# A change to a kernel

A Trainium2 kernel in Tile. Each change is traced through the code before it is run; then its result is given, and at the end why.

## The inputs

From the reference program:

~~~python
D_MODEL = 2048
BATCH = 1
SEQ = 512
DEPTH = 1
DEC_BATCH = 1
DEC_SEQ = 64
PAST_LEN = 512
CHUNK = 64
N_HEADS = 8
HEAD_DIM = 128
ATTN_W = N_HEADS * HEAD_DIM
CONV_GROUPS = 8
CONV_CH = D_MODEL - ATTN_W
CONV_WIDTH = 3
IN_COLS = 3 * ATTN_W + 3 * CONV_CH
D_FF = ((8 * D_MODEL + 3 * 256 - 1) // (3 * 256)) * 256
QBLOCK = 128
EPS = 1e-6
kernel_name = "stick_breaking_shortconv_hybrid_stream_step"
_drawn_inputs = setup_inputs
def setup_inputs(seed: int = 0) -> dict:
    key = jax.random.key(seed)
    ks = jax.random.split(key, 20)
    f32 = jnp.float32
    nrm = lambda k, shape, s: jax.random.normal(k, shape, f32) * s
    return {
        "x_prompt": nrm(ks[0], (BATCH, SEQ, D_MODEL), 1.0),
        "x_sample": nrm(ks[1], (DEC_BATCH, DEC_SEQ, D_MODEL), 1.0),
        "cache_k": nrm(ks[2], (DEPTH, DEC_BATCH, PAST_LEN, N_HEADS, HEAD_DIM), 1.0),
        "cache_v": nrm(ks[3], (DEPTH, DEC_BATCH, PAST_LEN, N_HEADS, HEAD_DIM), 1.0),
        "state_conv": nrm(ks[4], (DEPTH, DEC_BATCH, CONV_WIDTH - 1, CONV_CH), 1.0),
        "g_norm1": 1.0 + nrm(ks[5], (DEPTH, D_MODEL), 0.01),
        "w_in": nrm(ks[6], (DEPTH, D_MODEL, IN_COLS), D_MODEL ** -0.5),
        "g_q": 1.0 + nrm(ks[7], (DEPTH, HEAD_DIM), 0.01),
        "g_k": 1.0 + nrm(ks[8], (DEPTH, HEAD_DIM), 0.01),
        "conv_w": nrm(ks[9], (DEPTH, CONV_WIDTH, CONV_CH), CONV_WIDTH ** -0.5),
        "g_attn_out": 1.0 + nrm(ks[10], (DEPTH, ATTN_W), 0.01),
        "g_conv_out": 1.0 + nrm(ks[11], (DEPTH, CONV_CH), 0.01),
        "w_out": nrm(ks[12], (DEPTH, D_MODEL, D_MODEL), D_MODEL ** -0.5),
        "g_norm2": 1.0 + nrm(ks[13], (DEPTH, D_MODEL), 0.01),
        "w_gate": nrm(ks[14], (DEPTH, D_MODEL, D_FF), D_MODEL ** -0.5),
        "w_up": nrm(ks[15], (DEPTH, D_MODEL, D_FF), D_MODEL ** -0.5),
        "w_down": nrm(ks[16], (DEPTH, D_FF, D_MODEL), D_FF ** -0.5),
    }
def setup_inputs(seed=0):
    import zlib
    import numpy as np
    out = dict(_drawn_inputs(seed))
    spreads = {}
    factors = {'g_norm1': 3.739,
     'g_q': 8.0,
     'g_k': 5.404,
     'g_attn_out': 47.129,
     'g_conv_out': 43.536,
     'g_norm2': 31.593,
     'state_conv': 3.977}
    for name, (base, spread) in spreads.items():
        noise = np.random.default_rng([zlib.crc32(name.encode()), seed]).standard_normal(out[name].shape)
        drawn = base * np.exp(spread * noise) if base else spread * noise
        out[name] = __import__('jax').numpy.asarray(drawn.astype(out[name].dtype))
    for name, factor in factors.items():
        out[name] = (out[name] * factor).astype(out[name].dtype)
    return out
~~~

## The kernel

This version passes the check below.

~~~python
import heapq
import math
from contextlib import ExitStack
import concourse.bass as bass
import concourse.tile as tile
from concourse import mybir
from concourse.masks import make_identity
from concourse._compat import with_exitstack
F32 = mybir.dt.float32
F32R = mybir.dt.float32r
AF = mybir.ActivationFunctionType
ALU = mybir.AluOpType
PSUM = bass.MemoryType.PSUM
P = 128
TP = 512
TS = 64
T = TP + TS
HALF = T // 2
HALVES = ((0, HALF), (HALF, T))
D = 2048
KD = D // P
NH = 8
AW = NH * P
NG = 8
CW = NG * P
FF = 5632
NFF = FF // P
CH = 4
EPS = 1e-6
NEG = -1.0e30
QB = TP // P
class Pipeline:
    def __init__(self):
        self.now, self.seq, self.heap = 0, 0, []
    def spawn(self, gen, delay=0):
        self.seq += 1
        heapq.heappush(self.heap, (self.now + delay, self.seq, gen))
    def run_due(self):
        while self.heap and self.heap[0][0] <= self.now:
            gen = heapq.heappop(self.heap)[2]
            try:
                self.spawn(gen, next(gen))
            except StopIteration:
                pass
    def tick(self):
        self.now += 1
        self.run_due()
    def flush(self):
        while self.heap:
            self.now = max(self.now, self.heap[0][0])
            self.run_due()
@with_exitstack
def tile_hybrid_stream_step(
    ctx: ExitStack,
    tc: tile.TileContext,
    x_prompt, x_sample, cache_k, cache_v, state_conv, g_norm1, w_in, g_q, g_k, conv_w,
    g_attn_out, g_conv_out, w_out, g_norm2, w_gate, w_up, w_down,
    y_prompt, y_sample, k_prompt, v_prompt, conv_prompt, k_sample, v_sample, conv_sample,
):
    nc = tc.nc
    mm = nc.tensor.matmul
    xp, xs = x_prompt[0], x_sample[0]
    ck, cv = cache_k[0, 0], cache_v[0, 0]
    w_in, w_out, w_gate, w_up, w_down = w_in[0], w_out[0], w_gate[0], w_up[0], w_down[0]
    yp, ys = y_prompt[0], y_sample[0]
    kp, vp, ks, vs = k_prompt[0, 0], v_prompt[0, 0], k_sample[0, 0], v_sample[0, 0]
    ctx.enter_context(tc.manual_schedule(engines={mybir.EngineType.PE}))
    nc.scalar.preload_act_table_set("natural_log_exp_and_others")
    const = ctx.enter_context(tc.tile_pool(name="const", bufs=1, side="left"))
    wpool = ctx.enter_context(tc.tile_pool(name="wpool", bufs=2, side="left"))
    rpool = ctx.enter_context(tc.tile_pool(name="rpool", bufs=1, side="left"))
    tmp = ctx.enter_context(tc.tile_pool(name="tmp", bufs=2, side="left"))
    xt_dram = tc.dram_tile([KD, P, T], F32, name="xt_dram")
    ps_pj = ctx.enter_context(tc.tile_pool(name="ps_pj", bufs=3, space=PSUM))
    specs = []
    def col_chunk(w, col):
        specs.append((w[:, col : col + P].rearrange("(k p) c -> p k c", p=P), KD, P))
    for h in range(NH):
        for j in range(3):
            col_chunk(w_in, j * AW + h * P)
    for g in range(NG):
        for j in (1, 2, 0):
            col_chunk(w_in, 3 * AW + j * CW + g * P)
    for half in range(2):
        for c in range(D // 256):
            specs.append((w_out[half * AW : (half + 1) * AW, c * 256 : (c + 1) * 256]
                          .rearrange("(k p) c -> p k c", p=P), NH, 256))
    def down_specs(c):
        for d in range(D // 512):
            specs.append((w_down[c * CH * P : (c + 1) * CH * P, d * 512 : (d + 1) * 512]
                          .rearrange("(k p) c -> p k c", p=P), CH, 512))
    NCHK = NFF // CH
    ff_order = []
    for c in range(NCHK):
        for j in range(CH):
            ff_order.append(("gu", c * CH + j))
            if j == 0 and c > 0:
                ff_order.append(("down", c - 1))
    ff_order.append(("down", NCHK - 1))
    for kind, i in ff_order:
        if kind == "gu":
            col_chunk(w_gate, i * P)
            col_chunk(w_up, i * P)
        else:
            down_specs(i)
    ready = []
    def weight_tiles(i):
        src, nk, ncol = specs[i]
        raw = wpool.tile([P, 2048], F32, tag="raw", name=f"raw{i}")
        hi = wpool.tile([P, 2048], F32R, tag="whi", name=f"whi{i}")
        lo = wpool.tile([P, 2048], F32R, tag="wlo", name=f"wlo{i}")
        ready.append((hi.rearrange("p (k c) -> p k c", k=nk), lo.rearrange("p (k c) -> p k c", k=nk)))
        return raw, hi, lo, raw.rearrange("p (k c) -> p k c", k=nk), src
    def weight_parts(raw, hi, lo, a, b, lo_eng):
        nc.scalar.copy(out=hi[:, a:b], in_=raw[:, a:b])
        lo_eng.tensor_tensor(out=lo[:, a:b], in0=raw[:, a:b], in1=hi[:, a:b].bitcast(F32), op=ALU.subtract)
    def emit_weight(i):
        raw, hi, lo, raw3, src = weight_tiles(i)
        nc.sync.dma_start(out=raw3, in_=src)
        for a in (0, 1024):
            weight_parts(raw, hi, lo, a, a + 1024, nc.vector)
    pos = [0]
    def next_weight():
        i = pos[0]
        pos[0] += 1
        while len(ready) < min(i + 2, len(specs)):
            emit_weight(len(ready))
        out = ready[i]
        ready[i] = None
        return out
    pipe = Pipeline()
    def step(ps, whi, wlo, csl, xhi, xlo, k, nk, a, b):
        for n, (w_, x_) in enumerate(((whi, xhi), (wlo, xhi), (whi, xlo))):
            mm(ps, w_[:, k, csl], x_[:, k, a:b], start=(k == 0 and n == 0), stop=(k == nk - 1 and n == 2))
    def product(ps, whi, wlo, csl, xhi, xlo, nk, a, b):
        for k in range(nk):
            step(ps, whi, wlo, csl, xhi, xlo, k, nk, a, b)
            pipe.tick()
    def split(hi, lo, src, lo_eng=None):
        nc.scalar.copy(out=hi, in_=src)
        (lo_eng or nc.vector).tensor_tensor(out=lo, in0=src, in1=hi.bitcast(F32), op=ALU.subtract)
    ident = const.tile([P, P], F32, name="ident")
    make_identity(nc, ident)
    onef = const.tile([P, P], F32, name="onef")
    nc.vector.memset(onef, 1.0)
    oner = const.tile([P, P], F32R, name="oner")
    nc.vector.tensor_copy(oner, onef)
    neg1r = const.tile([P, P], F32R, name="neg1r")
    nc.vector.tensor_scalar(out=neg1r, in0=onef, scalar1=-1.0, scalar2=None, op0=ALU.mult)
    neg1f = const.tile([P, P], F32, name="neg1f")
    nc.vector.memset(neg1f, -1.0)
    trif = const.tile([P, P], F32, name="trif")
    nc.gpsimd.affine_select(out=trif, in_=neg1f, compare_op=ALU.is_ge, fill=0.0, base=0,
                            pattern=[[-1, P]], channel_multiplier=1)
    trir = const.tile([P, P], F32R, name="trir")
    nc.vector.tensor_copy(trir, trif)
    m01 = const.tile([P, P], F32, name="m01")
    nc.gpsimd.affine_select(out=m01, in_=onef, compare_op=ALU.is_ge, fill=0.0, base=-1,
                            pattern=[[1, P]], channel_multiplier=-1)
    mneg = const.tile([P, P], F32, name="mneg")
    nc.vector.tensor_scalar(out=mneg, in0=m01, scalar1=-NEG, scalar2=NEG, op0=ALU.mult, op1=ALU.add)
    s01 = const.tile([P, TS], F32, name="s01")
    nc.gpsimd.affine_select(out=s01, in_=onef[:, :TS], compare_op=ALU.is_ge, fill=0.0, base=TS - 1,
                            pattern=[[1, TS]], channel_multiplier=-1)
    nc.gpsimd.memset(s01[:TS, :], 0.0)
    sneg = const.tile([P, TS], F32, name="sneg")
    nc.vector.tensor_scalar(out=sneg, in0=s01, scalar1=-NEG, scalar2=NEG, op0=ALU.mult, op1=ALU.add)
    ps_z = tc.alloc_tile_pool(name="ps_z", bufs=1, space=PSUM)
    def misc(name):
        return ps_z.tile([P, 512], F32, tag="misc", name=name, bufs=2)
    rows = {}
    def load_vectors():
        r0 = 0
        for name, ap, n in (("gq", g_q[0], 1), ("gk", g_k[0], 1),
                            ("ga", g_attn_out[0], NH), ("gc", g_conv_out[0], NG),
                            ("cw", conv_w[0].rearrange("w d -> (w d)"), 3 * NG),
                            ("st", state_conv[0, 0].rearrange("w d -> (w d)"), 2 * NG), ("g2", g_norm2[0], KD)):
            rows[name] = r0
            nc.sync.dma_start(out=vraw[r0 : r0 + n, :], in_=ap.rearrange("(r c) -> r c", c=P))
            r0 += n
    g1c = const.tile([P, KD], F32, name="g1c")
    vec = const.tile([P, P], F32, name="vec")
    gqs = const.tile([P, 1], F32, name="gqs")
    def turn_vectors():
        ps = misc("ps_vec")
        nc.tensor.transpose(ps[:, :P], vraw, ident)
        nc.vector.tensor_copy(vec, ps[:, :P])
        nc.vector.tensor_scalar(out=gqs, in0=vec[:, rows["gq"] : rows["gq"] + 1], scalar1=1.0 / math.sqrt(P),
                                scalar2=None, op0=ALU.mult)
    epst = const.tile([P, 5], F32, name="epst")
    nc.vector.memset(epst, EPS)
    nhalf = const.tile([P, 5], F32, name="nhalf")
    nc.vector.memset(nhalf, -0.5)
    def col(name, i=0):
        return vec[:, rows[name] + i : rows[name] + i + 1]
    xpool = tc.alloc_tile_pool(name="xpool", bufs=1, side="right")
    xhi = xpool.tile([P, KD, T], F32R, name="xhi")
    xlo = xpool.tile([P, KD, T], F32R, name="xlo")
    apool = tc.alloc_tile_pool(name="apool", bufs=1, side="left")
    o_attn = apool.tile([P, NH, T], F32, name="o_attn")
    hpool = tc.alloc_tile_pool(name="hpool", bufs=1, side="left")
    vraw = hpool.tile([P, P], F32, name="vraw")
    nc.vector.memset(vraw, 0.0)
    g1raw = hpool.tile([KD, P], F32, name="g1raw")
    R1 = rpool.tile([P, T], F32, tag="R", name="R1", bufs=2)
    XCH = ((0, 1), (1, 2), (2, 4), (4, 6), (6, 8), (8, 12), (12, 16))
    SCH = ((0, 4), (4, 8), (8, 16))
    ssx = rpool.tile([P, 5, len(XCH)], F32, name="ssx")
    nc.vector.memset(ssx, 1.0)
    nc.vector.memset(ssx[:, 4, :], 0.0)
    nc.vector.memset(ssx[TS:, 4, :], 1.0)
    xin, xsn = {}, {}
    def load_x(c):
        k0, k1 = XCH[c]
        xin[c] = hpool.tile([P, 4, (k1 - k0) * P], F32, name=f"xin{c}")
        nc.sync.dma_start(out=xin[c], in_=xp[:, k0 * P : k1 * P].rearrange("(i p) c -> p i c", p=P))
    def load_s(c):
        k0, k1 = SCH[c]
        xsn[c] = hpool.tile([TS, (k1 - k0) * P], F32, name=f"xsn{c}")
        nc.sync.dma_start(out=xsn[c], in_=xs[:, k0 * P : k1 * P])
    def turn_samples(c):
        k0, k1 = SCH[c]
        pss = misc(f"psx_s{c}")
        for k in range(k1 - k0):
            nc.tensor.transpose(pss[:, k * TS : (k + 1) * TS], xsn[c][:, k * P : (k + 1) * P], ident[:TS, :TS])
        return pss
    def turn_x(kt, c, k, sc, pss):
        psx = ps_z.tile([P, 512], F32, tag=f"z{kt % 3}", name=f"psx{kt}")
        for i in range(4):
            nc.tensor.transpose(psx[:, i * P : (i + 1) * P], xin[c][:, i, k * P : (k + 1) * P], ident)
        if kt < NH:
            st = o_attn[:, kt, :]
        elif kt < KD - 1:
            st = hpool.tile([P, T], F32, tag="st", name=f"st{kt}", bufs=7)
        else:
            st = rpool.tile([P, T], F32, tag="R", name=f"st{kt}", bufs=2)
        nc.scalar.copy(out=st[:, :TP], in_=psx)
        ks_ = kt - SCH[sc][0]
        nc.scalar.copy(out=st[:, TP:], in_=pss[:, ks_ * TS : (ks_ + 1) * TS])
        stores.append((kt, st))
        nc.vector.tensor_scalar(out=xhi[:, kt, :], in0=st, scalar1=g1c[:, kt : kt + 1], scalar2=None, op0=ALU.mult)
        nc.vector.scalar_tensor_tensor(out=xlo[:, kt, :], in0=st, scalar=g1c[:, kt : kt + 1],
                                       in1=xhi[:, kt, :].bitcast(F32), op0=ALU.mult, op1=ALU.subtract)
    squares = [(c, i) for c in range(len(XCH)) for i in range(4)] + [(c, 4) for c in range(len(SCH))]
    def square(c, i):
        src = xin[c][:, i, :] if i < 4 else xsn[c]
        r = src.shape[0]
        nc.scalar.activation(out=src, in_=src, func=AF.Square, accum_out=ssx[:r, i, c : c + 1])
    LAG = 3
    stores = []
    with tc.manual_schedule(engines={mybir.EngineType.Activation, mybir.EngineType.DVE, mybir.EngineType.SP}):
        raw, hi, lo, raw3, src = weight_tiles(0)
        w0h, w0l = ready[0]
        def load_w0(q):
            nc.sync.dma_start(out=raw3[:, 4 * q : 4 * q + 4, :], in_=src[:, 4 * q : 4 * q + 4, :])
        load_x(0)
        load_s(0)
        nc.sync.dma_start(out=g1raw, in_=g_norm1[0].rearrange("(r c) -> r c", c=P))
        load_x(1)
        load_w0(0)
        load_x(2)
        load_x(3)
        load_s(1)
        load_w0(1)
        load_x(4)
        load_s(2)
        load_x(5)
        load_w0(2)
        load_x(6)
        load_w0(3)
        w1 = weight_tiles(1)
        nc.sync.dma_start(out=w1[3], in_=w1[4])
        q0ps = [ps_pj.tile([P, HALF], F32, tag="pj", name="pj") for _ in HALVES]
        for kt in range(KD + LAG):
            if kt == 14:
                load_vectors()
            if kt == KD - 1:
                for kt_, st in stores:
                    nc.sync.dma_start(out=xt_dram[kt_], in_=st)
                stores.clear()
            for sc, (k0, k1) in enumerate(SCH):
                if kt == k0:
                    pss, psc = turn_samples(sc), sc
            if kt == 0:
                psg = misc("ps_g1")
                nc.tensor.transpose(psg[:, :KD], g1raw, ident[:KD, :KD])
                nc.vector.tensor_copy(out=g1c, in_=psg[:, :KD])
            for c, (k0, k1) in enumerate(XCH):
                if k0 <= kt < k1:
                    turn_x(kt, c, kt - k0, psc, pss)
            if kt in (0, 4, 8, 12):
                weight_parts(raw, hi, lo, kt * P, (kt + 4) * P, nc.gpsimd)
            if kt in (15, 16):
                weight_parts(*w1[:3], (kt - 15) * 1024, (kt - 14) * 1024, nc.gpsimd)
            if kt >= 4 and squares and XCH[squares[0][0]][1] <= kt:
                square(*squares.pop(0))
            if kt >= LAG:
                for ps, (a, b) in zip(q0ps, HALVES):
                    step(ps, w0h, w0l, slice(0, P), xhi, xlo, kt - LAG, KD, a, b)
        pos[0] = 1
        while squares:
            square(*squares.pop(0))
        nc.sync.dma_start(out=xt_dram[KD - 1], in_=stores[0][1])
        turn_vectors()
        ssr = rpool.tile([P, 5], F32, name="ssr")
        nc.vector.reduce_sum(out=ssr, in_=ssx, axis=mybir.AxisListType.X)
        nc.vector.tensor_scalar(out=ssr, in0=ssr, scalar1=1.0 / D, scalar2=EPS, op0=ALU.mult, op1=ALU.add)
        rst = rpool.tile([P, 5], F32, name="rst")
        nc.gpsimd.tensor_tensor(out=rst, in0=ssr, in1=nhalf, op=ALU.pow)
    def row_scale():
        psr = misc("ps_r1")
        psr2 = misc("ps_r1s")
        for i in range(5):
            n = P if i < 4 else TS
            dst = psr[:, i * P : (i + 1) * P] if i < 4 else psr2[:, :TS]
            mm(dst, onef[:n, :], dg[:n, i, :n], start=True, stop=True)
        nc.vector.tensor_copy(R1[:, :TP], psr)
        nc.vector.tensor_copy(R1[:, TP:], psr2[:, :TS])
    hpool.release()
    def rsqrt_mean(dst, src, n, width):
        ms = tmp.tile([P, HALF], F32, tag="ms", name="ms", bufs=1)[:, :width]
        y = tmp.tile([P, HALF], F32, tag="y", name="y")[:, :width]
        t = tmp.tile([P, HALF], F32, tag="t", name="t", bufs=1)[:, :width]
        nc.vector.tensor_scalar(out=ms, in0=src, scalar1=1.0 / n, scalar2=EPS, op0=ALU.mult, op1=ALU.add)
        nc.scalar.activation(out=y, in_=ms, func=AF.Ln)
        nc.scalar.activation(out=y, in_=y, func=AF.Exp, scale=-0.5)
        nc.vector.tensor_tensor(out=t, in0=y, in1=y, op=ALU.mult)
        nc.vector.scalar_tensor_tensor(out=t, in0=t, scalar=-0.5, in1=ms, op0=ALU.mult, op1=ALU.mult)
        nc.vector.scalar_tensor_tensor(out=dst, in0=t, scalar=1.5, in1=y, op0=ALU.add, op1=ALU.mult)
    def channel_sums(src_hi, src_lo, a, b, name):
        ps = misc(name)[:, : b - a]
        mm(ps, oner, src_hi, start=True, stop=False)
        mm(ps, oner, src_lo, start=False, stop=True)
        return ps
    UW = T + 4
    cpool = tc.alloc_tile_pool(name="cpool", bufs=1, side="left")
    t1 = tc.alloc_tile_pool(name="t1", bufs=1, side="left")
    dg = t1.tile([P, 5, P], F32, tag="vtok", name="dg")
    for i in range(5):
        n = P if i < 4 else TS
        nc.vector.tensor_scalar(out=dg[:n, i, :n], in0=ident[:n, :n], scalar1=rst[:n, i : i + 1], scalar2=None,
                                op0=ALU.mult)
    def project(evac, banks=(None, None), defer=None):
        whi, wlo = next_weight()
        for bank, (a, b) in zip(banks, HALVES):
            if bank:
                ps = ps_z.tile([P, 512], F32, tag=bank, name="pjz")[:, :HALF]
            else:
                ps = ps_pj.tile([P, HALF], F32, tag="pj", name="pj")
            product(ps, whi, wlo, slice(0, P), xhi, xlo, KD, a, b)
            if defer is None:
                evac(ps, a, b)
            else:
                defer.append((evac, ps, a, b))
    lags = [0]
    def norm_evac(name, gcol, dst_f, dst_hi, dst_lo, first, after=None):
        E = t1.tile([P, T], F32, tag="E", name=f"E{name}", bufs=2)
        def rest(a, b, sh, sl):
            if first:
                lags[0] += 5
            yield 12 + lags[0] if first else 12
            ss = channel_sums(sh, sl, a, b, "ss")
            r = tmp.tile([P, HALF], F32, tag="r", name="r")
            rsqrt_mean(r, ss, P, HALF)
            nc.vector.scalar_tensor_tensor(out=dst_f[:, a:b], in0=E[:, a:b], scalar=gcol, in1=r,
                                           op0=ALU.mult, op1=ALU.mult)
            e = min(b, TP)
            split(dst_hi[:, a:e], dst_lo[:, a:e], dst_f[:, a:e])
            if after and b == T:
                pipe.spawn(after)
        def evac(ps, a, b):
            nc.vector.tensor_tensor(out=E[:, a:b], in0=ps, in1=R1[:, a:b], op=ALU.mult)
            sq = tmp.tile([P, HALF], F32, tag="sq", name="sq")
            sh = tmp.tile([P, HALF], F32R, tag="sh", name="sh")
            sl = tmp.tile([P, HALF], F32R, tag="sl", name="sl")
            nc.scalar.activation(out=sq, in_=E[:, a:b], func=AF.Square)
            split(sh, sl, sq)
            pipe.spawn(rest(a, b, sh, sl))
        return evac
    def to_tokens(src, name, dst):
        pa = misc(f"{name}a")
        for i in range(4):
            nc.tensor.transpose(pa[:, i * P : (i + 1) * P], src[:, i * P : (i + 1) * P], ident)
        nc.vector.tensor_copy(out=dst[:, 0:4, :].rearrange("p i c -> p (i c)"), in_=pa)
        yield 8
        pb = misc(f"{name}b")
        nc.tensor.transpose(pb[:, :P], src[:, T - P : T], ident)
        nc.scalar.copy(out=dst[:, 4, :], in_=pb[:, :P])
    def softplus(dst, ps, scratch):
        nc.scalar.activation(out=scratch, in_=ps, func=AF.Abs)
        nc.scalar.activation(out=scratch, in_=scratch, func=AF.Exp, scale=-1.0)
        nc.scalar.activation(out=scratch, in_=scratch, func=AF.Ln, bias=1.0)
        nc.vector.scalar_tensor_tensor(out=dst, in0=ps, scalar=0.0, in1=scratch, op0=ALU.max, op1=ALU.add)
    kw = dict(start=False, skip_group_check=True)
    def attend(h, st):
        qf, qh, ql, kf, kh, kl, kcT, cV = (st[n] for n in ("qf", "qh", "ql", "kf", "kh", "kl", "kcT", "cV"))
        yield 15
        z = [ps_z.tile([P, 512], F32, tag=f"z{i}", name=f"z{i}") for i in range(3)]
        zb = [z[0], z[1][:, :384], z[2][:, :256], z[2][:, 256:384]]
        pr = [t1.tile([P, (T, 384, 384)[i]], F32, tag=f"pr{i}", name=f"pr{i}") for i in range(3)]
        pb = [pr[0][:, :512], pr[1], pr[2][:, :256], pr[2][:, 256:384]]
        ph = [t1.tile([P, (T, 384, 256)[i]], F32R, tag=f"ph{i}", name=f"ph{i}") for i in range(3)]
        pl = [t1.tile([P, (T, 384, 256)[i]], F32R, tag=f"pl{i}", name=f"pl{i}") for i in range(3)]
        width = (512, 384, 256)
        full = (512, 384, 384)
        def scores(i):
            kk, q0 = slice(i * P, (i + 1) * P), i * P
            if i == 3:
                mm(zb[i], kf[:, kk], qf[:, q0:TP], stop=False, **kw)
                return
            for n, (a_, b_) in enumerate(((kh, qh), (kl, qh), (kh, ql))):
                mm(zb[i], a_[:, kk], b_[:, q0:TP], start=(n == 0), stop=False, skip_group_check=True)
        for b in (2, 1, 0):
            parts = (2, 3) if b == 2 else (b,)
            w = full[b]
            for i in parts:
                scores(i)
            softplus(pr[b][:, :w], z[b][:, :w], pr[b][:, :w])
            for i in parts:
                nc.gpsimd.tensor_tensor(out=pb[i][:, :P], in0=pb[i][:, :P], in1=m01, op=ALU.mult)
            split(ph[b][:, : width[b]], pl[b][:, : width[b]], pr[b][:, : width[b]])
            if b == 2:
                nc.gpsimd.tensor_tensor(out=pb[2][:, P:], in0=pb[2][:, P:], in1=pb[3], op=ALU.add)
                s1h = t1.tile([P, 256], F32R, tag="s1h", name="s1h")
                s1l = t1.tile([P, 256], F32R, tag="s1l", name="s1l")
                split(s1h, s1l, pb[2])
            if b == 1:
                nc.gpsimd.tensor_tensor(out=pb[1][:, P:], in0=pb[1][:, P:], in1=pb[2], op=ALU.add)
                s0h = t1.tile([P, 384], F32R, tag="s0h", name="s0h")
                s0l = t1.tile([P, 384], F32R, tag="s0l", name="s0l")
                split(s0h, s0l, pb[1])
        zs = misc("zs")
        for b in (4, 3, 2, 1, 0):
            lk = kf[:, T - P : T] if b == 4 else kcT[:, b * P : (b + 1) * P]
            mm(zs[:, b * TS : b * TS + P], lk, qf[:, T - P : T], start=True, stop=True, skip_group_check=True)
        zc = t1.tile([P, 320], F32, tag="zc", name="zc")
        nc.scalar.copy(out=zc, in_=zs[:, TS : TS + 320])
        yield 2
        ktok = t1.tile([P, 5, P], F32, tag="ktok", name="ktok")
        yield from to_tokens(kf, "kt", ktok)
        nc.sync.dma_start(out=kp[:, h, :].rearrange("(i p) d -> p i d", p=P), in_=ktok[:, 0:4, :])
        nc.sync.dma_start(out=ks[:, h, :], in_=ktok[TS:, 4, :])
        def weights(b):
            for i in ((2, 3) if b == 2 else (b,)):
                nc.vector.scalar_tensor_tensor(out=zb[i][:, :P], in0=zb[i][:, :P], scalar=0.0, in1=mneg,
                                               op0=ALU.min, op1=ALU.add)
            nc.scalar.activation(out=pr[b][:, : full[b]], in_=z[b][:, : full[b]], func=AF.Exp)
            split(ph[b][:, : width[b]], pl[b][:, : width[b]], pr[b][:, : width[b]])
        yield 18
        mm(zb[3], trif, pb[3], stop=False, **kw)
        mm(zb[2][:, P:], neg1f, pb[3], stop=False, **kw)
        mm(zb[2], trir, ph[2], stop=False, **kw)
        mm(zb[2], trir, pl[2], stop=True, **kw)
        weights(2)
        yield 5
        mm(zb[1], trir, ph[1], stop=False, **kw)
        mm(zb[1], trir, pl[1], stop=False, **kw)
        mm(zb[1][:, P:], neg1r, s1h, stop=False, **kw)
        mm(zb[1][:, P:], neg1r, s1l, stop=True, **kw)
        weights(1)
        yield 5
        mm(zb[0], trir, ph[0][:, :TP], stop=False, **kw)
        mm(zb[0], trir, pl[0][:, :TP], stop=False, **kw)
        mm(zb[0][:, P:], neg1r, s0h, stop=False, **kw)
        mm(zb[0][:, P:], neg1r, s0l, stop=True, **kw)
        weights(0)
        yield 16
        vtok, vh, vl = st["vtok"], st["vh"], st["vl"]
        po = misc("po")
        mm(po[:, 384:512], vtok[:, 3, :], pb[3], start=True, stop=False, skip_group_check=True)
        for i in (2, 1, 0):
            for n, (a_, b_) in enumerate(((vh, ph[i]), (vl, ph[i]), (vh, pl[i]))):
                mm(po[:, i * P : 512], a_[:, i, :], b_[:, : 512 - i * P], stop=(i == 0 and n == 2), **kw)
        nc.scalar.copy(out=o_attn[:, h, :TP], in_=po)
        sp = t1.tile([P, T], F32, tag="pr0", name="sp")
        softplus(sp[:, :320], zc, sp[:, :320])
        nc.gpsimd.tensor_tensor(out=sp[:, 256:320], in0=sp[:, 256:320], in1=s01, op=ALU.mult)
        sh = t1.tile([P, T], F32R, tag="ph0", name="sph")
        sl = t1.tile([P, T], F32R, tag="pl0", name="spl")
        sums = sp[:, 320:]
        nc.gpsimd.tensor_copy(sums[:, 192:256], sp[:, 256:320])
        for b in (2, 1, 0):
            nc.gpsimd.tensor_tensor(out=sums[:, b * TS : (b + 1) * TS], in0=sums[:, (b + 1) * TS : (b + 2) * TS],
                                    in1=sp[:, (b + 1) * TS : (b + 2) * TS], op=ALU.add)
        split(sh, sl, sp)
        yield 18
        cz = misc("cz")
        mm(cz[:, :320], trir, sh[:, :320], start=True, stop=False, skip_group_check=True)
        mm(cz[:, :320], trir, sl[:, :320], stop=False, **kw)
        mm(cz[:, :256], neg1r, sh[:, 320:], stop=False, **kw)
        mm(cz[:, :256], neg1r, sl[:, 320:], stop=True, **kw)
        ws = t1.tile([P, 384], F32, tag="pr1", name="ws")
        nc.gpsimd.memset(ws[:, :TS], 0.0)
        nc.vector.tensor_tensor(out=ws[:, TS:], in0=cz[:, :320], in1=zc, op=ALU.add)
        nc.vector.scalar_tensor_tensor(out=ws[:, 320:], in0=ws[:, 320:], scalar=0.0, in1=sneg,
                                       op0=ALU.min, op1=ALU.add)
        nc.scalar.activation(out=ws[:, TS:], in_=ws[:, TS:], func=AF.Exp)
        yield 16
        os_ = misc("os")
        for b in range(5):
            lv = vtok[:, 4, :] if b == 4 else cV[:, b, :]
            mm(os_[:, :P], lv, ws[:, b * TS : b * TS + P], start=(b == 0), stop=(b == 4))
        nc.scalar.copy(out=o_attn[:, h, TP:], in_=os_[:, TS:P])
    def values(h, st, Ev):
        yield 5
        vtok = t1.tile([P, 5, P], F32, tag="vtok", name="vtok")
        yield from to_tokens(Ev, "vt", vtok)
        nc.sync.dma_start(out=vp[:, h, :].rearrange("(i p) d -> p i d", p=P), in_=vtok[:, 0:4, :])
        nc.sync.dma_start(out=vs[:, h, :], in_=vtok[TS:, 4, :])
        vh = t1.tile([P, 3, P], F32R, tag="vh", name="vh")
        vl = t1.tile([P, 3, P], F32R, tag="vl", name="vl")
        split(vh, vl, vtok[:, 0:3, :])
        st.update(vtok=vtok, vh=vh, vl=vl)
    def keys_cached(st):
        yield 20
        kc = misc("kc")
        for i in range(4):
            nc.tensor.transpose(kc[:, i * P : (i + 1) * P], st["cK"][:, i, :], ident)
        st["kcT"] = t1.tile([P, TP], F32, tag="kcT", name="kcT")
        nc.scalar.copy(out=st["kcT"], in_=kc)
    def head(h):
        st = {}
        st["cK"] = t1.tile([P, 4, P], F32, tag="cK", name="cK")
        st["cV"] = t1.tile([P, 4, P], F32, tag="cV", name="cV", bufs=2)
        nc.sync.dma_start(out=st["cK"], in_=ck[:, h, :].rearrange("(i p) d -> p i d", p=P))
        nc.sync.dma_start(out=st["cV"], in_=cv[:, h, :].rearrange("(i p) d -> p i d", p=P))
        for n in ("q", "k"):
            st[n + "f"] = t1.tile([P, T], F32, tag=n + "f", name=n + "f")
            st[n + "h"] = t1.tile([P, TP], F32R, tag=n + "h", name=n + "h")
            st[n + "l"] = t1.tile([P, TP], F32R, tag=n + "l", name=n + "l")
        q_evac = norm_evac("q", gqs, st["qf"], st["qh"], st["ql"], h == 0)
        k_evac = norm_evac("k", col("gk"), st["kf"], st["kh"], st["kl"], h == 0, after=attend(h, st))
        pipe.spawn(keys_cached(st))
        if h == 0:
            waiting = [(q_evac, ps, a, b) for ps, (a, b) in zip(q0ps, HALVES)]
            project(k_evac, (None, "z1"), waiting)
            row_scale()
            for evac, ps, a, b in waiting:
                evac(ps, a, b)
        else:
            project(q_evac)
            project(k_evac)
        Ev = t1.tile([P, T], F32, tag="E", name="Ev", bufs=2)
        def v_evac(ps, a, b):
            nc.vector.tensor_tensor(out=Ev[:, a:b], in0=ps, in1=R1[:, a:b], op=ALU.mult)
        project(v_evac, ("z2", None) if h == 0 else (None, None))
        pipe.spawn(values(h, st, Ev))
    for h in range(NH):
        head(h)
    cstate = rpool.tile([P, 2, 2, NG], F32, name="cstate")
    bt = {}
    def open_b():
        pipe.flush()
        t1.release()
        bt["pool"] = bpool = tc.alloc_tile_pool(name="bpool", bufs=1, side="left")
        bt["oc"] = bpool.tile([P, NG, T], F32, name="o_conv")
        bt["ah"] = bpool.tile([P, NH, T], F32R, name="mixa_hi")
        bt["al"] = bpool.tile([P, NH, T], F32R, name="mixa_lo")
    def make_mix(src, gname, hi, lo, rows_of):
        R = rpool.tile([P, T], F32, tag="R", name=f"R{gname}", bufs=2)
        for a, b in HALVES:
            acc = tmp.tile([P, HALF], F32, tag="acc", name="acc", bufs=1)
            for i in range(8):
                sq = acc if i == 0 else tmp.tile([P, HALF], F32, tag="sq", name="sqg")
                nc.scalar.activation(out=sq, in_=src[:, i, a:b], func=AF.Square)
                if i:
                    nc.gpsimd.tensor_tensor(out=acc, in0=acc, in1=sq, op=ALU.add)
            sh = tmp.tile([P, HALF], F32R, tag="sh", name="shg")
            sl = tmp.tile([P, HALF], F32R, tag="sl", name="slg")
            split(sh, sl, acc)
            yield rows_of
            ss = channel_sums(sh, sl, a, b, "ssg")
            rsqrt_mean(R[:, a:b], ss, 8 * P, HALF)
        for i in range(8):
            for a, b in HALVES:
                m = tmp.tile([P, HALF], F32, tag="r", name="m")
                nc.vector.scalar_tensor_tensor(out=m, in0=src[:, i, a:b], scalar=col(gname, i), in1=R[:, a:b],
                                               op0=ALU.mult, op1=ALU.mult)
                split(hi[:, i, a:b], lo[:, i, a:b], m)
            yield 2
    def conv_group(g):
        gates = []
        def evac_gc(ps, a, b):
            t = tmp.tile([P, HALF], F32, tag="sq", name="gcr")
            nc.vector.tensor_tensor(out=t, in0=ps, in1=R1[:, a:b], op=ALU.mult)
            nc.vector.tensor_tensor(out=t, in0=t, in1=R1[:, a:b], op=ALU.mult)
            gates.append(t)
        project(evac_gc)
        u = cpool.tile([P, UW], F32, tag="u", name="u")
        c = cpool.tile([P, UW - 2], F32, tag="c", name="c")
        nc.gpsimd.memset(u[:, 0:2], 0.0)
        for r in range(2):
            nc.gpsimd.tensor_copy(u[:, TP + 2 + r : TP + 3 + r], col("st", r * NG + g))
        def evac_hc(ps, a, b):
            t = gates[0] if a == 0 else gates[1]
            e = min(b, TP)
            nc.vector.tensor_tensor(out=u[:, a + 2 : e + 2], in0=ps[:, : e - a], in1=t[:, : e - a], op=ALU.mult)
            if b > TP:
                nc.vector.tensor_tensor(out=u[:, TP + 4 :], in0=ps[:, e - a :], in1=t[:, e - a :], op=ALU.mult)
        project(evac_hc)
        nc.gpsimd.tensor_copy(cstate[:, 0, :, g], u[:, TP : TP + 2])
        nc.gpsimd.tensor_copy(cstate[:, 1, :, g], u[:, UW - 2 : UW])
        nc.scalar.activation(out=c, in_=u[:, 0 : UW - 2], func=AF.Copy, scale=col("cw", g))
        for r in (1, 2):
            nc.vector.scalar_tensor_tensor(out=c, in0=u[:, r : UW - 2 + r], scalar=col("cw", r * NG + g), in1=c,
                                           op0=ALU.mult, op1=ALU.add)
        def evac_gb(ps, a, b):
            if not bt:
                open_b()
            o_conv = bt["oc"]
            t = tmp.tile([P, HALF], F32, tag="y", name="gbr")
            nc.vector.tensor_tensor(out=t, in0=ps, in1=R1[:, a:b], op=ALU.mult)
            e = min(b, TP)
            nc.vector.tensor_tensor(out=o_conv[:, g, a:e], in0=t[:, : e - a], in1=c[:, a:e], op=ALU.mult)
            if b > TP:
                nc.vector.tensor_tensor(out=o_conv[:, g, TP:], in0=t[:, e - a :], in1=c[:, TP + 2 :], op=ALU.mult)
        project(evac_gb)
    for g in range(NG):
        conv_group(g)
        if g == 1:
            pipe.spawn(make_mix(o_attn, "ga", bt["ah"], bt["al"], 30))
    pipe.flush()
    def state_out():
        yield 6
        pst = misc("ps_state")
        nc.tensor.transpose(pst[:32, :P], cstate.rearrange("p a r g -> p (a r g)"), ident)
        cst = rpool.tile([32, P], F32, name="cst")
        nc.scalar.copy(out=cst, in_=pst[:32, :P])
        nc.sync.dma_start(out=conv_prompt[0, 0].rearrange("r (g c) -> (r g) c", c=P), in_=cst[:16, :])
        nc.sync.dma_start(out=conv_sample[0, 0].rearrange("r (g c) -> (r g) c", c=P), in_=cst[16:, :])
    xpool.release()
    ypool = tc.alloc_tile_pool(name="ypool", bufs=1, side="right")
    x2 = ypool.tile([P, KD, T], F32, name="x2")
    mpool = tc.alloc_tile_pool(name="mpool", bufs=1, side="right")
    mixc_hi = mpool.tile([P, NG, T], F32R, name="mixc_hi")
    mixc_lo = mpool.tile([P, NG, T], F32R, name="mixc_lo")
    for kt in range(KD):
        nc.sync.dma_start(out=x2[:, kt, :], in_=xt_dram[kt])
    def out_proj(mhi, mlo, after=None):
        for c in range(D // 256):
            whi, wlo = next_weight()
            for j in range(2):
                kt = 2 * c + j
                for a, b in HALVES:
                    ps = ps_pj.tile([P, HALF], F32, tag="pj", name="pjo")
                    product(ps, whi, wlo, slice(j * P, (j + 1) * P), mhi, mlo, 8, a, b)
                    nc.vector.tensor_tensor(out=x2[:, kt, a:b], in0=ps, in1=x2[:, kt, a:b], op=ALU.add)
                if after:
                    after(kt)
    pipe.spawn(state_out())
    pipe.spawn(make_mix(bt["oc"], "gc", mixc_hi, mixc_lo, 40))
    out_proj(bt["ah"], bt["al"])
    pipe.flush()
    bt["pool"].release()
    cpool.release()
    apool.release()
    h2pool = tc.alloc_tile_pool(name="h2pool", bufs=1, side="left")
    h2hi = h2pool.tile([P, KD, T], F32R, name="h2hi")
    h2lo = h2pool.tile([P, KD, T], F32R, name="h2lo")
    acc2 = [h2pool.tile([P, HALF], F32, name=f"acc2_{i}") for i in range(2)]
    def after_b2(kt):
        nc.scalar.activation(out=h2hi[:, kt, :], in_=x2[:, kt, :], func=AF.Copy, scale=col("g2", kt))
        nc.vector.scalar_tensor_tensor(out=h2lo[:, kt, :], in0=x2[:, kt, :], scalar=col("g2", kt),
                                       in1=h2hi[:, kt, :].bitcast(F32), op0=ALU.mult, op1=ALU.subtract)
        for i, (a, b) in enumerate(HALVES):
            if kt == 0:
                nc.scalar.activation(out=acc2[i], in_=x2[:, kt, a:b], func=AF.Square)
            else:
                sq = tmp.tile([P, HALF], F32, tag="sq", name="sq2")
                nc.scalar.activation(out=sq, in_=x2[:, kt, a:b], func=AF.Square)
                nc.gpsimd.tensor_tensor(out=acc2[i], in0=acc2[i], in1=sq, op=ALU.add)
    out_proj(mixc_hi, mixc_lo, after_b2)
    R2 = rpool.tile([P, T], F32, tag="R", name="R2", bufs=2)
    parts2 = []
    for i in range(2):
        sh = tmp.tile([P, HALF], F32R, tag="sh", name="sh2")
        sl = tmp.tile([P, HALF], F32R, tag="sl", name="sl2")
        split(sh, sl, acc2[i])
        parts2.append((sh, sl))
    def row_scale2():
        for i, (a, b) in enumerate(HALVES):
            ss = channel_sums(*parts2[i], a, b, "ss2")
            rsqrt_mean(R2[:, a:b], ss, D, HALF)
    mpool.release()
    fpool = tc.alloc_tile_pool(name="fpool", bufs=1, side="right")
    turn = [0]
    def ps_tile(name):
        turn[0] += 1
        if turn[0] % 2:
            return ps_pj.tile([P, HALF], F32, tag="pj", name=name)
        return ps_z.tile([P, 512], F32, tag=f"z{turn[0] // 2 % 3}", name=name)[:, :HALF]
    hts = {}
    def gate_up(ft):
        hh = fpool.tile([P, T], F32R, tag="hh", name=f"hh{ft}", bufs=6)
        hl = fpool.tile([P, T], F32R, tag="hl", name=f"hl{ft}", bufs=6)
        hts[ft] = (hh, hl)
        ss = []
        def gate_evac(ps, a, b):
            gt = tmp.tile([P, HALF], F32, tag="y", name="gt")
            s = tmp.tile([P, HALF], F32, tag="r", name="s")
            nc.vector.tensor_tensor(out=gt, in0=ps, in1=R2[:, a:b], op=ALU.mult)
            nc.scalar.activation(out=s, in_=gt, func=AF.Silu)
            ss.append(s)
        whi, wlo = next_weight()
        waiting = []
        for a, b in HALVES:
            ps = ps_tile("pg")
            product(ps, whi, wlo, slice(0, P), h2hi, h2lo, KD, a, b)
            waiting.append((ps, a, b))
            if ft == 0 and a == 0:
                continue
            if ft == 0:
                row_scale2()
            for args in waiting:
                gate_evac(*args)
            waiting = []
        whi, wlo = next_weight()
        for i, (a, b) in enumerate(HALVES):
            ps = ps_tile("pu")
            product(ps, whi, wlo, slice(0, P), h2hi, h2lo, KD, a, b)
            ut = tmp.tile([P, HALF], F32, tag="sq", name="ut")
            nc.vector.tensor_tensor(out=ut, in0=ps, in1=R2[:, a:b], op=ALU.mult)
            nc.vector.tensor_tensor(out=ut, in0=ut, in1=ss[i], op=ALU.mult)
            split(hh[:, a:b], hl[:, a:b], ut)
    obs = {}
    def store_y(kt, half):
        c, j = kt // 2, kt % 2
        js = slice(j * P, (j + 1) * P)
        alone = c == KD // 2 - 1
        cs = slice(kt * P, (kt + 1) * P) if alone else slice(c * 256, (c + 1) * 256)
        if half == 0 and j == 0:
            obs["p"] = fpool.tile([P, 4, 256], F32, tag="ob", name="ob", bufs=2)
            obs["s"] = fpool.tile([TS, 256], F32, tag="obs", name="obs", bufs=2)
        ob, os_ = obs["p"], obs["s"]
        yield 5
        po = misc("pot")
        for i in (0, 1):
            nc.tensor.transpose(po[:, i * P : (i + 1) * P], x2[:, kt, (2 * half + i) * P : (2 * half + i + 1) * P], ident)
        if half:
            po2 = misc("pot2")
            nc.tensor.transpose(po2[:TS, :P], x2[:, kt, TP:], ident)
        nc.vector.tensor_copy(out=ob[:, 2 * half : 2 * half + 2, js],
                              in_=po[:, :256].rearrange("p (i c) -> p i c", i=2))
        sel = js if alone else slice(0, 256)
        if alone or j:
            nc.sync.dma_start(out=yp[2 * half * P : (2 * half + 2) * P, cs].rearrange("(i p) c -> p i c", p=P),
                              in_=ob[:, 2 * half : 2 * half + 2, sel])
        if half:
            nc.scalar.copy(out=os_[:, js], in_=po2[:TS, :P])
            if alone or j:
                nc.scalar.dma_start(out=ys[:, cs], in_=os_[:, sel])
    def down(c):
        last = c == NCHK - 1
        for d in range(D // 512):
            whi, wlo = next_weight()
            pss = {}
            def part(j, i, f):
                kt = 4 * d + j
                cs = slice(j * P, (j + 1) * P)
                a, b = HALVES[i]
                if f == 0:
                    pss[j, i] = ps_tile("pd")
                hh, hl = hts[c * CH + f]
                for n, (w_, x_) in enumerate(((whi, hh), (wlo, hh), (whi, hl))):
                    mm(pss[j, i], w_[:, f, cs], x_[:, a:b], start=(f == 0 and n == 0), stop=(f == CH - 1 and n == 2))
                pipe.tick()
                if f == CH - 1:
                    nc.vector.tensor_tensor(out=x2[:, kt, a:b], in0=pss[j, i], in1=x2[:, kt, a:b], op=ALU.add)
                    if last:
                        pipe.spawn(store_y(kt, i))
            if d == 0:
                order = [(j, i, f) for f in range(CH) for j in (0, 1) for i in (0, 1)]
                order += [(j, i, f) for j in (2, 3) for i in (0, 1) for f in range(CH)]
            else:
                order = [(j, i, f) for j in range(4) for i in (0, 1) for f in range(CH)]
            for args in order:
                part(*args)
    for kind, i in ff_order:
        if kind == "gu":
            gate_up(i)
        else:
            down(i)
    pipe.flush()
    ps_z.release()
    fpool.release()
    ypool.release()
    h2pool.release()
_INS = ["x_prompt", "x_sample", "cache_k", "cache_v", "state_conv", "g_norm1", "w_in", "g_q", "g_k", "conv_w",
        "g_attn_out", "g_conv_out", "w_out", "g_norm2", "w_gate", "w_up", "w_down"]
_OUTS = [((1, 512, 2048), "float32"), ((1, 64, 2048), "float32"),
         ((1, 1, 512, 8, 128), "float32"), ((1, 1, 512, 8, 128), "float32"), ((1, 1, 2, 1024), "float32"),
         ((1, 1, 64, 8, 128), "float32"), ((1, 1, 64, 8, 128), "float32"), ((1, 1, 2, 1024), "float32")]
def kernel(**inputs):
    import numpy as _np
    import concourse.bacc as _bacc
    import concourse.tile as _tile
    from concourse import mybir as _mybir
    from concourse.bass_utils import run_bass_kernel_spmd as _run
    nc = _bacc.Bacc("TRN2", target_bir_lowering=False, num_devices=1, dynamic_dma_scratch_size=1024)
    arrays, args = {}, []
    for name in _INS:
        a = _np.ascontiguousarray(inputs[name])
        arrays[f"in_{name}_dram"] = a
        args.append(nc.dram_tensor(f"in_{name}_dram", a.shape, _mybir.dt.from_np(a.dtype), kind="ExternalInput").ap())
    for i, (shape, dtype) in enumerate(_OUTS):
        dt = _mybir.dt.from_np(_np.dtype(dtype))
        args.append(nc.dram_tensor(f"out_{i}_dram", shape, dt, kind="ExternalOutput").ap())
    with _tile.TileContext(nc) as tc:
        tile_hybrid_stream_step(tc, *args)
    r = _run(nc, [arrays], core_ids=[0])
    return tuple(r.results[0][f"out_{i}_dram"] for i in range(len(_OUTS)))
~~~

## The check

Each version is built for the chip and then run in the instruction-level simulator with its race detector on. The run must end, and the outputs must be finite and agree with the reference within bounds. A version can fail by a data race, a semaphore race, a deadlock, NaN or inf, wrong values, a read of memory that it has not written, or a refusal by the build. The simulator fills memory that was never written with NaN and refuses most reads of bytes that still belong to an earlier tile. Tile gives a tile its slot at its first write; tiles of one tag take their slots in the order in which the code first writes them, while other ready work may be reordered; a deadlock over slots is found when the kernel is built. The race detector takes semaphore waits and drains, with what follows from them, as order. Queue order serves between TensorE's matmuls and transposes, except in the row-tile case below; on another engine it does not order a compute instruction's write after an earlier compute instruction's read, whatever the distance. It also counts as data races, when nothing orders them, two engines on one PSUM bank and 32-partition quadrant, reads included; two matmuls from different row tiles of one tiling mode into one bank and quadrant; and two Pool instructions in which different Q7 cores both read or both write the same 16 partitions, the cores being counted from each operand's start partition. A wait on an engine's compute instruction covers its earlier compute instructions. Most reads of SBUF or PSUM bytes last written under another tensor's name are refused, padding included.

## Change 1, to the kernel above

~~~diff
--- before.py
+++ after.py
@@ -104,18 +104,22 @@
         else:
             down_specs(i)
     ready = []
-    def weight_tiles(i):
+    def weight_raw(i):
         src, nk, ncol = specs[i]
         raw = wpool.tile([P, 2048], F32, tag="raw", name=f"raw{i}")
+        return raw, raw.rearrange("p (k c) -> p k c", k=nk), src
+    def weight_split(i):
+        nk = specs[i][1]
         hi = wpool.tile([P, 2048], F32R, tag="whi", name=f"whi{i}")
         lo = wpool.tile([P, 2048], F32R, tag="wlo", name=f"wlo{i}")
         ready.append((hi.rearrange("p (k c) -> p k c", k=nk), lo.rearrange("p (k c) -> p k c", k=nk)))
-        return raw, hi, lo, raw.rearrange("p (k c) -> p k c", k=nk), src
+        return hi, lo
     def weight_parts(raw, hi, lo, a, b, lo_eng):
         nc.scalar.copy(out=hi[:, a:b], in_=raw[:, a:b])
         lo_eng.tensor_tensor(out=lo[:, a:b], in0=raw[:, a:b], in1=hi[:, a:b].bitcast(F32), op=ALU.subtract)
     def emit_weight(i):
-        raw, hi, lo, raw3, src = weight_tiles(i)
+        raw, raw3, src = weight_raw(i)
+        hi, lo = weight_split(i)
         nc.sync.dma_start(out=raw3, in_=src)
         for a in (0, 1024):
             weight_parts(raw, hi, lo, a, a + 1024, nc.vector)
@@ -249,7 +253,8 @@
     LAG = 3
     stores = []
     with tc.manual_schedule(engines={mybir.EngineType.Activation, mybir.EngineType.DVE, mybir.EngineType.SP}):
-        raw, hi, lo, raw3, src = weight_tiles(0)
+        raw, raw3, src = weight_raw(0)
+        hi, lo = weight_split(0)
         w0h, w0l = ready[0]
         def load_w0(q):
             nc.sync.dma_start(out=raw3[:, 4 * q : 4 * q + 4, :], in_=src[:, 4 * q : 4 * q + 4, :])
@@ -268,13 +273,16 @@
         load_w0(2)
         load_x(6)
         load_w0(3)
-        w1 = weight_tiles(1)
-        nc.sync.dma_start(out=w1[3], in_=w1[4])
+        raw1, raw1v, src1 = weight_raw(1)
+        hi1, lo1 = weight_split(1)
+        nc.sync.dma_start(out=raw1v, in_=src1)
         q0ps = [ps_pj.tile([P, HALF], F32, tag="pj", name="pj") for _ in HALVES]
         for kt in range(KD + LAG):
             if kt == 14:
                 load_vectors()
             if kt == KD - 1:
+                raw2, raw2v, src2 = weight_raw(2)
+                nc.sync.dma_start(out=raw2v, in_=src2)
                 for kt_, st in stores:
                     nc.sync.dma_start(out=xt_dram[kt_], in_=st)
                 stores.clear()
@@ -291,7 +299,7 @@
             if kt in (0, 4, 8, 12):
                 weight_parts(raw, hi, lo, kt * P, (kt + 4) * P, nc.gpsimd)
             if kt in (15, 16):
-                weight_parts(*w1[:3], (kt - 15) * 1024, (kt - 14) * 1024, nc.gpsimd)
+                weight_parts(raw1, hi1, lo1, (kt - 15) * 1024, (kt - 14) * 1024, nc.gpsimd)
             if kt >= 4 and squares and XCH[squares[0][0]][1] <= kt:
                 square(*squares.pop(0))
             if kt >= LAG:
@@ -307,6 +315,9 @@
         nc.vector.tensor_scalar(out=ssr, in0=ssr, scalar1=1.0 / D, scalar2=EPS, op0=ALU.mult, op1=ALU.add)
         rst = rpool.tile([P, 5], F32, name="rst")
         nc.gpsimd.tensor_tensor(out=rst, in0=ssr, in1=nhalf, op=ALU.pow)
+    hi2, lo2 = weight_split(2)
+    for a in (0, 1024):
+        weight_parts(raw2, hi2, lo2, a, a + 1024, nc.vector)
     def row_scale():
         psr = misc("ps_r1")
         psr2 = misc("ps_r1s")
@@ -357,8 +368,8 @@
         E = t1.tile([P, T], F32, tag="E", name=f"E{name}", bufs=2)
         def rest(a, b, sh, sl):
             if first:
-                lags[0] += 5
-            yield 12 + lags[0] if first else 12
+                lags[0] += 3
+            yield 12 + lags[0] if first else 13
             ss = channel_sums(sh, sl, a, b, "ss")
             r = tmp.tile([P, HALF], F32, tag="r", name="r")
             rsqrt_mean(r, ss, P, HALF)
@@ -394,7 +405,7 @@
     kw = dict(start=False, skip_group_check=True)
     def attend(h, st):
         qf, qh, ql, kf, kh, kl, kcT, cV = (st[n] for n in ("qf", "qh", "ql", "kf", "kh", "kl", "kcT", "cV"))
-        yield 15
+        yield 15 + (4 if h == 0 else 0)
         z = [ps_z.tile([P, 512], F32, tag=f"z{i}", name=f"z{i}") for i in range(3)]
         zb = [z[0], z[1][:, :384], z[2][:, :256], z[2][:, 256:384]]
         pr = [t1.tile([P, (T, 384, 384)[i]], F32, tag=f"pr{i}", name=f"pr{i}") for i in range(3)]
~~~

### Trace

1. Hunks in order.
 - `weight_tiles` becomes `weight_raw` (tag `raw`) and `weight_split` (tags `whi`, `wlo`, plus the append to `ready`). `emit_weight` calls both.
 - In the manual block, weights 0 and 1 go through the new functions. `w1[...]` becomes `raw1, raw1v, src1, hi1, lo1`.
 - At `kt == KD - 1`, `raw2` is made and loaded on SP before the `xt_dram` stores.
 - After the manual block come `weight_split(2)` and two `weight_parts` calls on ACT and DVE.
 - `rest`: the first-head lag grows by 3 per call, not 5; other heads yield 13, not 12.
 - `attend`: head 0 yields 19, not 15.

2. Names. `weight_tiles` and `w1` have no remaining use. `weight_raw` returns `raw, view, src` and `weight_split` returns `hi, lo`, and each call unpacks that count. `load_w0` closes over `raw3` and `src`, which are still weight 0's. `for a in (0, 1024)` rebinds an outer `a`, but the nested functions take `a` as a parameter or bind it themselves. Closed.

3. `ready` indices. `weight_split(0)`, `(1)`, `(2)` append in that order, so there are 3 entries. `pos[0] = 1`; the first `next_weight` has i=1, and `len(ready) < 3` is false, so nothing is emitted and weight 1 goes to head 0's k. The next has i=2, emits weight 3 and returns weight 2, head 0's v. `specs` order is q, k, v, so the match holds. At the end `min(i + 2, len(specs))` still bounds it. Each weight is emitted exactly once.

4. Does the SP DMA into `raw2` block for ever? Tag `raw` has 2 slots: raw0, raw1, then raw2 in raw0's. The last reader of raw0 is `weight_parts(raw, hi, lo, kt * P, ...)` at kt=12: an ACT copy of columns 1536:2048 and a Pool subtract. Both precede kt=15 in code. They need `load_w0(3)`, issued on SP before the loop, and the first `whi`/`wlo` slots. The ACT work before that copy needs x loads, issued ahead too, and PE transposes. The manual SP order puts raw2 after `load_vectors` (kt=14), and nothing up to the kt=12 parts needs a later SP transfer. The `st` tiles 8 to 14 fill exactly 7 slots, so no turn waits for the stores now placed behind raw2. The transfer waits, then goes.

5. Does raw2 land over bytes still being read? The slot release depends on all accessors of raw0, the Pool subtract included, and Tile makes the semaphores. raw2 is 16 k by 128 columns, all 2048 written by one DMA before `weight_parts(raw2, ...)` reads 0:1024 and 1024:2048. Nothing unwritten is read.

6. `hi2`/`lo2`. Slots: weight 0 and weight 1 hold the two. hi2 takes hi0's, whose last readers are the q matmuls, ending at kt=18 with `step(..., 15, ...)`, all in code before `weight_split(2)`. PE's order up to there has no dependence on weight 2. `turn_vectors` follows on PE and needs only `vraw` and `ident`. Then k's product uses weight 1, split at kt=15 and 16, before the first `product`. hi3 takes hi1's slot in `project(v_evac)`, after k's matmuls; raw3 takes raw1's, last read at kt=16. Each wait points backwards.

7. Engines and dtypes: the ACT copy F32 to F32R and the DVE subtract with `bitcast(F32)` are the `emit_weight` operations, SBUF to SBUF, all starting at partition 0. No tile is new in size or count, so no space grows.

8. First-head timing. q's steps do not tick. k's product ticks to 32, and four evacs spawn `rest` at 32. Tick 33 gives lags 3, 6, 9, 12, so dues are 33+15=48, 51, 54, 57 (formerly 50, 55, 60, 65). `attend` is spawned at 57 and its body starts at 76 (formerly 80). `keys_cached` runs at 21, so `st["kcT"]` exists when `attend` first executes.

9. Could PE block on `sh`/`sl` with 2 buffers and 4 evacs? The third `sh` needs the sums at 48 to finish, the fourth those at 51; their own sums are at 54 and 57, later in PE order. DVE and ACT are not manual here, so a waiting write does not hold other ready work. Tag E: Ev's first write is at 48 and needs Eq's slot, last read in the rest at 51. PE gets there through v's second half, in a `pj` slot whose q/k tenant is evacuated after `row_scale`, without Ev. No cycle.

10. PSUM for head 0: `z1` (k second half) is evacuated in code at 32, `z2` (v first half) at 48; `attend` takes them at 76. `misc` has 2 slots in order kc, psr, psr2, ss four times, vta (70), zs (76). Each tile is filled without a yield and read at once by ACT or DVE.

11. Does head 0 collide with head 1? Head 0's attend: 76, 78, 86, 104, 109, 114, 130 (po), 148 (cz), 164 (os). values: 70 and 78, before `st["vtok"]` is read at 130. Head 1 starts at 64: q rests at 94 and 110, k rests at 126 and 142, attend body at 157. Its `pr1` needs `ws`, read by `os` at 164 later in PE order. Does PE need pr1 between? From 157 to 163 head 1's `attend` has it do scores, zs and `kta`, which use q, k and kcT only; the z tiles were freed by `weights` at 104 to 114. PE reaches 164. `zc` was last read at 148. The overlap was 156 to 168 formerly, now shorter.

12. vtok: head 1's values run at 160+1+5=166, after os at 164. kcT of head 1 is written at 85, after zs at 76. qf at 94 follows the reads at 76; kf at 126 follows the transposes at 86.

13. Middle and last heads, period 96: k rest at 78, attend at 93, then 121, 147 (po), 165, 181 (os). The next attend is at 189, next vtok at 198, next kcT at 117, next qf at 126. E: Eq is read last at 46, before Ev at 80; Ek at 78, before the next Eq at 112. For head 7 the k rest at 78 precedes conv, and `open_b` flushes before `t1.release()`. One tick more closes everywhere.

14. Weighing: no race, unwritten read or slot cycle appeared, and arithmetic is unchanged. The riskiest new access is SP's early write of raw2 into raw0's slot; the kt=12 `weight_parts`, earlier in code and independent of later SP work, closes it. The forecast is a pass, with the builder's slot handling on a manual SP queue as the residual doubt.

Verdict before the run: it passes the check (chance of passing: 90 in 100).

### Result

The version passed the check.

## Why change 1 passed

A near version deadlocked:

~~~text
DeadlockException: Deadlock detected!
Tile u_5614 (needed by I-5616, InstMemset from kernel.py::595) is waiting for a slot of tag 'u' (without tag= or offset=, a tile's tag is its name) of pool 'cpool' (bufs=1); all of that tag's slots are held by u_5212.
Tile cV_1505 (needed by I-1507, InstDMACopy from kernel.py::530) is waiting for a slot of tag 'cV' (without tag= or offset=, a tile's tag is its name) of pool 't1' (bufs=2); all of that tag's slots are held by cV_536, cV_847.
[cut]
~~~

From that version to this one (the hunks that bear on the fault; 6 others are left out):

~~~diff
--- before.py
+++ after.py
@@ -362,5 +369,5 @@
         def rest(a, b, sh, sl):
             if first:
-                lags[0] += 5
+                lags[0] += 3
             yield 12 + lags[0] if first else 13
             ss = channel_sums(sh, sl, a, b, "ss")
@@ -399,5 +406,5 @@
     def attend(h, st):
         qf, qh, ql, kf, kh, kl, kcT, cV = (st[n] for n in ("qf", "qh", "ql", "kf", "kh", "kl", "kcT", "cV"))
-        yield 15 + (10 if h == 0 else 0)
+        yield 15 + (4 if h == 0 else 0)
         z = [ps_z.tile([P, 512], F32, tag=f"z{i}", name=f"z{i}") for i in range(3)]
         zb = [z[0], z[1][:, :384], z[2][:, :256], z[2][:, 256:384]]
~~~

The tight place is the overlap of head 0's late `attend` with head 1, set by `lags[0] += 3` and `yield 15 + (4 if h == 0 else 0)`. Head 0's body starts at tick 76, writes `ws` (tag `pr1`) at 148 and runs the `os` matmuls at 164. Head 1 writes its own `pr1` at 157 and its `vtok` at 166. So head 1 only waits for head 0, whose remaining PE work stands ahead of any that needs those tiles.

The near version kept 5 and 10: body at 90, `ws` at 162, `os` at 178. Head 1's `pr1` (157) then took the one slot before `ws`. Its `weights(1)` stands at 190 in the fixed PE order, behind `os`, which reads `ws`: a cycle. A second stands behind it: had `ws` got its slot, the `vt` tiles at 166 and 174 would hold both `misc` slots while waiting for head 0's `vtok`, which `os` must read after getting a `misc` slot.

Likely, since the message is cut: `cV_1505` would be head 2's, waiting on two held slots, which fits head 0's `os` never running; `u_5614` is a later waiter. The deciding rule, first writes in code order, comes from the check's statement. Splitting `weight_tiles` looks inert, because `hi2` is first written at the same place either way; not run alone.

The trace in hindsight. The forecast was right. Steps 11 and 12 decided it: `ws` at 148 before head 1's `pr1` at 157, `os` at 164 before head 1's `vtok` at 166. Their recounts hold, as do step 8's 48, 51, 54, 57 and 76. Step 14 names the early `raw2` load as riskiest; the hunks printed from the near version do not touch that load, and its deadlock is explained by the delays instead. The result settles the residual doubt about the builder's slots with SP under manual order. It says nothing about speed on a chip.

To carry over. When delays in a software pipeline change, recompute the tick of every first write of a shared tag across neighbouring heads. Check that, in the fixed PE order, no earlier head's write or PSUM tile must wait for a later head's release that itself depends on the PE work so held up or on PE work behind it.
